# A change to a kernel

A Trainium2 kernel in Tile. Each change is traced through the code before it is run; then its result is given, and at the end why.

## The inputs

From the reference program:

~~~python
D_MODEL = 1024
BATCH = 1
SEQ = 256
DEPTH = 1
CHUNK = 64
Q_BLOCK = 128
HG_HEADS = 8
HG_DK = 128
HG_DV = D_MODEL // HG_HEADS
HG_KW = HG_HEADS * HG_DK
HG_VW = HG_HEADS * HG_DV
FOX_HEADS = 8
FOX_DH = 128
FOX_W = FOX_HEADS * FOX_DH
MEM_LEN = 256
MEM_HEADS = 4
MEM_DH = D_MODEL // MEM_HEADS
D_FF = 2816
N_BRANCH = 2
EPS = 1e-6
IN_SPLITS = [HG_KW, HG_KW, HG_VW, HG_VW, FOX_W, FOX_W, FOX_W, FOX_HEADS, N_BRANCH * D_MODEL]
IN_COLS = sum(IN_SPLITS)
IN_OFFSETS = list(np.cumsum(IN_SPLITS)[:-1])
kernel_name = "hgrn2_fox_macaron_sandwich_hybrid"
_drawn_inputs = setup_inputs
def setup_inputs(seed: int = 0) -> dict:
    key = jax.random.key(seed)
    ks = iter(jax.random.split(key, 40))
    f32 = jnp.float32
    def w(shape, fan_in):
        return jax.random.normal(next(ks), shape, f32) * (fan_in ** -0.5)
    def gain(shape):
        return 1.0 + 0.05 * jax.random.normal(next(ks), shape, f32)
    L, D = DEPTH, D_MODEL
    return {
        "x": jax.random.normal(next(ks), (BATCH, SEQ, D), f32),
        "mem": jax.random.normal(next(ks), (BATCH, MEM_LEN, D), f32),
        "ffn1_pre_g": gain((L, D)),
        "ffn1_w_in": w((L, D, 2 * D_FF), D),
        "ffn1_w_down": w((L, D_FF, D), D_FF),
        "ffn1_post_g": gain((L, D)),
        "mix_pre_g": gain((L, D)),
        "w_in": w((L, D, IN_COLS), D),
        "hg_lb_logits": 0.5 * jax.random.normal(next(ks), (L + 1, HG_HEADS, HG_DK), f32),
        "hg_norm_g": gain((L, HG_VW)),
        "fox_f_bias": 1.0 + 0.5 * jax.random.normal(next(ks), (L, FOX_HEADS), f32),
        "w_branch_a": w((L, HG_VW, D), HG_VW),
        "w_branch_b": w((L, FOX_W, D), FOX_W),
        "b_gate": 0.02 * jax.random.normal(next(ks), (L, N_BRANCH * D), f32),
        "w_out": w((L, D, D), D),
        "mix_post_g": gain((L, D)),
        "mem_pre_g": gain((L, D)),
        "mem_kv_g": gain((L, D)),
        "w_mq": w((L, D, D), D),
        "w_mkv": w((L, D, 2 * D), D),
        "w_mo": w((L, D, D), D),
        "mem_post_g": gain((L, D)),
        "ffn2_pre_g": gain((L, D)),
        "ffn2_w_in": w((L, D, 2 * D_FF), D),
        "ffn2_w_down": w((L, D_FF, D), D_FF),
        "ffn2_post_g": gain((L, D)),
    }
def setup_inputs(seed=0):
    import zlib
    import numpy as np
    out = dict(_drawn_inputs(seed))
    spreads = {}
    factors = {'b_gate': 8.0, 'ffn2_pre_g': 2.951, 'ffn2_post_g': 4.199}
    for name, (base, spread) in spreads.items():
        noise = np.random.default_rng([zlib.crc32(name.encode()), seed]).standard_normal(out[name].shape)
        drawn = base * np.exp(spread * noise) if base else spread * noise
        out[name] = __import__('jax').numpy.asarray(drawn.astype(out[name].dtype))
    for name, factor in factors.items():
        out[name] = (out[name] * factor).astype(out[name].dtype)
    return out
~~~

## The kernel

This version passes the check below. Parts that the changes do not touch are left out, as marked.

~~~python
import math
from contextlib import ExitStack, contextmanager
import concourse.bass as bass
import concourse.tile as tile
from concourse import mybir
from concourse.masks import make_identity
from concourse._compat import with_exitstack
F32 = mybir.dt.float32
F32R = mybir.dt.float32r
I32 = mybir.dt.int32
AF = mybir.ActivationFunctionType
ALU = mybir.AluOpType
AX = mybir.AxisListType
P = 128
D = 1024
T = 256
KB = D // P
D_FF = 2816
FC = 256
GF = 344
NFF = D_FF // FC
EPS = 1e-6
SC_RSTD = 0.375
BIG = 1e30
LEVELS = (0, 1, 2, 4, 8, 16, 32)
STAG = 3
L_ACT = 21
L_F1 = 24
L_IA = 36
L_WO = 28
L_MK = 108
L_MO = 21
L_F2 = 44
L_OA = 20
F_T = (8, 26)
F_O = (27, 42)
L_Y = 16
M_O = (24, 36)
R_AT = (18, 52, 86, 120, 160, 206, 252, 298, 344)
WARM = 8
X_AT = 11
QUADS_1 = (5, 8)
QUADS_2 = (3, 5, 7, 9)
PLAN = {("i_a", 0): 1, ("f_a", 0): 1, ("f_a", 1): 1, ("q_a", 0): 1, ("q_a", 1): 1, ("q_b", 0): 1, ("q_b", 1): 1, ("gates", 1): 1, ("gates", 2): 1, ("br_a", 0): 1, ("br_b", 0): 1, ("br_a", 1): 1, ("br_b", 1): 1, ("w_out", 0): 1, ("mk", 3): 1, ("mq", 1): 1}
_ORDER = [
    ("f1_in", 4 * NFF), ("f1_dn", 2 * NFF),
    ("q_a", 8), ("f_a", 8), ("i_a", 8), ("q_b", 8), ("k_b", 8), ("v_b", 8),
    ("gates", 16), ("br_a", 8), ("br_b", 8), ("w_out", 8),
    ("mk", 8), ("mv", 8), ("mq", 8), ("mo", 8),
    ("f2_in", 4 * NFF), ("f2_dn", 2 * NFF),
]
_AT = {}
_n = 0
for _name, _cnt in _ORDER:
    _AT[_name] = _n
    _n += _cnt
N_UNITS = _n
@with_exitstack
def block_kernel(ctx: ExitStack, tc: tile.TileContext, wts, head_in, gf_in, x_in, mem_in, memT_in, cols, rows, fbias, masks, out):
    nc = tc.nc
    V, S, G, PE = nc.vector, nc.scalar, nc.gpsimd, nc.tensor
    cp = ctx.enter_context(tc.tile_pool(name="consts", bufs=1))
    wp = ctx.enter_context(tc.tile_pool(name="weights", bufs=4))
    mp = ctx.enter_context(tc.tile_pool(name="data", bufs=21))
    sp = ctx.enter_context(tc.tile_pool(name="small", bufs=8))
    dp = ctx.enter_context(tc.tile_pool(name="dram", bufs=1, space=bass.MemoryType.DRAM))
    pp = ctx.enter_context(tc.tile_pool(name="psum", bufs=2, space=bass.MemoryType.PSUM))
    log = []
    def MM(*args, **kw):
        log.append(PE.matmul(*args, **kw).ins)
    @contextmanager
    def after(i):
        with tc.high_priority(), tc.issue_after(log[min(i, len(log) - 1)]):
            yield
    count = [0]
    def nm(s):
        count[0] += 1
        return f"{s}_{count[0]}"
    def m4(shape, dt=F32, n="m"):
        return mp.tile(shape, dt, tag="m4", name=nm(n))
    def s1(n=1, dt=F32, name="s"):
        return sp.tile([P, n], dt, tag=f"s{n}", name=nm(name), bufs=16)
    def acc():
        return pp.tile([P, 512], F32, tag="acc", name=nm("acc"), bufs=4)
    def mm():
        return pp.tile([P, 512], F32, tag="mm", name=nm("mm"), bufs=2)
    def trp():
        return pp.tile([P, 512], F32, tag="tr", name=nm("tr"), bufs=2)
    cache = {}
    loads = []
    def parts_of():
        return [wp.tile([P, D], F32R, tag=t, name=nm(t), bufs=8) for t in ("hi", "lo")]
    def load_split(src, n=512):
        raw = wp.tile([P, D], F32, tag="raw", name=nm("raw"), bufs=4)
        hi, lo = parts_of()
        r, h, l = raw, hi, lo
        if n < 512:
            r, h, l = (p.rearrange("p (k n) -> p k n", k=2)[:, :, :n] for p in (raw, hi, lo))
        loads.append(nc.sync.dma_start(r, src).ins)
        S.copy(h, r)
        V.tensor_tensor(out=l, in0=r, in1=h.bitcast(F32), op=ALU.subtract)
        return hi, lo
    def unit(name, i):
        u = _AT[name] + i
        if u not in cache:
            cache[u] = load_split(wts[u - 4])
        return cache[u]
    def chunk(name, c):
        return [unit(name, 4 * c + i) for i in range(4)]
    def blk(units, kb, n=512):
        hi, lo = units[kb // 2]
        o = (kb % 2) * 512
        return hi[:, o : o + n], lo[:, o : o + n]
    def split(hi, lo, src):
        S.copy(hi, src)
        V.tensor_tensor(out=lo, in0=src, in1=hi.bitcast(F32), op=ALU.subtract)
    class Pair:
        def __init__(self, n=2):
            self.h, self.l = [], []
            for _ in range(n):
                self.more()
        def more(self):
            self.h.append(m4([P, 4, T], F32R, "hT"))
            self.l.append(m4([P, 4, T], F32R, "lT"))
        def hi(self, kb, a=0, b=T):
            return self.h[kb // 4][:, kb % 4, a:b]
        def lo(self, kb, a=0, b=T):
            return self.l[kb // 4][:, kb % 4, a:b]
    def proj_tok(ps, X, units, h, n=512):
        a, b = h * P, h * P + P
        for kb in range(KB):
            wh, wl = blk(units, kb, n)
            MM(ps, X.hi(kb, a, b), wh, start=(kb == 0), stop=False)
            MM(ps, X.hi(kb, a, b), wl, start=False, stop=False)
            MM(ps, X.lo(kb, a, b), wh, start=False, stop=(kb == KB - 1))
    def proj_col(ps, X, units, cb):
        a, b = cb * P, cb * P + P
        for kb in range(KB):
            wh, wl = blk(units, kb)
            MM(ps, wh[:, a:b], X.hi(kb), start=(kb == 0), stop=False)
            MM(ps, wh[:, a:b], X.lo(kb), start=False, stop=False)
            MM(ps, wl[:, a:b], X.hi(kb), start=False, stop=(kb == KB - 1))
    def proj_col2(X, units, cbs):
        ps = mm()
        for j, cb in enumerate(cbs):
            proj_col(ps[:, j * T : (j + 1) * T], X, units, cb)
        return ps.rearrange("p (c t) -> p c t", c=2)
    def bc(a, shape, dim):
        return a.unsqueeze(dim).to_broadcast(shape)
    ones = cp.tile([P, P], F32, name="ones")
    V.memset(ones, 1.0)
    ident = cp.tile([P, P], F32, name="ident")
    make_identity(nc, ident)
    warm = s1(name="warm")
    xs = cp.tile([P, 2, D], F32, name="xs")
    cols_s = cp.tile([P, 64], F32, name="cols_s")
    fb_s = cp.tile([8, 1], F32, name="fb_s")
    masks_s = cp.tile([P, len(LEVELS), 64], I32, name="masks_s")
    junk = cp.tile([P, 512], F32, name="junk")
    G_F1, G_MIX, G_MEM, G_KV, G_F2, G_HG, C_LB = 0, 8, 16, 24, 32, 40, 48
    def rstd_of(s, scaled=True):
# ... lines 162 to 174 left out
        V.scalar_tensor_tensor(out=y, in0=w, scalar=80.0, in1=z, op0=ALU.add, op1=ALU.mult)
        if not scaled:
            return y
        r = s1(name="rstd")
        V.tensor_scalar(out=r, in0=y, scalar1=-SC_RSTD, scalar2=None, op0=ALU.mult)
        return r
    def ssq(dst, src):
        S.activation(junk[:, : src.shape[-1]], src, AF.Square, accum_out=dst)
    def rstd_x(src):
        s = s1(2, name="ss2")
        for j in range(2):
            ssq(s[:, j : j + 1], src[j])
        return rstd_of(s)
    def x_halves(h):
        return [xs[:, h, 0:512], xs[:, h, 512:]]
    def row_of(r2):
        ps = trp()
        for h in range(2):
            dg = sp.tile([P, P], F32, tag="diag", name=nm("diag"), bufs=2)
            V.tensor_scalar(out=dg, in0=ident, scalar1=r2[h], scalar2=None, op0=ALU.mult)
            MM(ps[:, h * P : (h + 1) * P], ones, dg, start=True, stop=True)
        row = sp.tile([P, T], F32, tag="row", name=nm("row"), bufs=2)
        S.copy(row, ps[:, :T])
        return row
    def gain_split(X, kb, src, g, a=0, b=T, first=False):
        gs = cols_s[:, g + kb : g + kb + 1] if isinstance(g, int) else g
        if first:
            V.tensor_scalar(out=X.hi(kb, a, b), in0=src, scalar1=gs, scalar2=None, op0=ALU.mult)
        else:
            S.activation(X.hi(kb, a, b), src, AF.Copy, scale=gs)
        V.scalar_tensor_tensor(out=X.lo(kb, a, b), in0=src, scalar=gs, in1=X.hi(kb, a, b).bitcast(F32), op0=ALU.mult, op1=ALU.subtract)
    def mixed(X, r):
# ... lines 207 to 211 left out
        N = Pair()
# ... lines 213 to 216 left out
        def form(o, x, y, op):
            for q in range(2):
                V.tensor_tensor(out=o[:, 2 * q : 2 * q + 2], in0=x(q), in1=y(q), op=op)
        def of(t):
            return lambda q: t[:, 2 * q : 2 * q + 2]
        def block(h, j):
            return lambda q: full[q][:, :, h * P : h * P + P].rearrange("p (k e) t -> p k e t", e=2)[:, :, j]
# ... lines 224 to 233 left out
    def to_T(X, src, h, g, qs=(0, 1)):
        for q in qs:
            ps = trp()
            for j in range(4):
                kb = 4 * q + j
                PE.transpose(ps[:, j * P : (j + 1) * P], src(kb), ident)
            for j in range(4):
                gain_split(X, 4 * q + j, ps[:, j * P : (j + 1) * P], g, h * P, h * P + P)
    def x_blocks(h):
        return lambda kb: xs[:, h, kb * P : (kb + 1) * P]
    def score_psum():
        return [p[:, a * T : (a + 1) * T] for p in (acc(), acc()) for a in range(2)]
    def load_row(i):
        r = m4([P, D], n="grow")
        nc.sync.dma_start(r, rows[i].partition_broadcast(P))
        return r
    def post(ps, h, grow, factor=1.0, store=False):
        s = s1(2, name="ss2")
        ts = []
        for j in range(2):
            ssq(s[:, j : j + 1], ps[j])
            t = sp.tile([P, 512], F32, tag="z2", name=nm("post"), bufs=3)
# ... lines 256 to 262 left out
    def post_last(ps, h, grow, factor):
        s = s1(2, name="ss2")
        ts = []
        for j in range(2):
# ... lines 267 to 275 left out
            t = sp.tile([P, 512], F32, tag="z2", name=nm("post"), bufs=3)
# ... lines 277 to 293 left out
    def ffn(w_in, w_dn, X, r2, n_tok, i_row, quads, sums, first_half, second_half=None):
# ... lines 295 to 297 left out
        def flush(n):
            if late:
                c = late.pop(0)
                tr = trp()
                trv = tr.rearrange("p (j t) -> p j t", j=2)
                with after(n):
                    for h in range(2):
                        for j in range(2):
                            PE.transpose(trv[:, j, h * P : (h + 1) * P], ats[c, h][:, j * P : (j + 1) * P], ident)
                    split(acts[c][:, 0], acts[c][:, 1], trv)
        mix = []
        def flush_half(c, h, n):
            trv = trp().rearrange("p (j t) -> p j t", j=2)[:, :, :P]
            hs = slice(h * P, h * P + P)
            with after(n):
                for j in range(2):
                    PE.transpose(trv[:, j], ats[c, h][:, j * P : (j + 1) * P], ident)
                split(acts[c][:, 0, :, hs], acts[c][:, 1, :, hs], trv)
        def act_evac(ps, c, h):
            sg = sp.tile([P, FC], F32, tag="c1", name=nm("sg"), bufs=7)
            if mix:
                silu = S.activation(sg, ps[:, :FC], AF.Silu)
            else:
                silu = S.activation(sg, ps[:, :FC], AF.Silu, scale=r2[h])
            if c == NFF - 1 and (c, 1 - h) in ats and not first_half:
                with tc.issue_after(silu.ins):
                    S.activation(warm, ones[:, 0:1], AF.Sqrt)
            a = sp.tile([P, FC], F32, tag="c1", name=nm("at"), bufs=7)
# ... lines 326 to 332 left out
        def quad(c, n_down):
# ... lines 334 to 336 left out
            def two(src):
                hi, lo = (p.rearrange("p (i n) -> p i n", i=2) for p in parts_of())
                split(hi, lo, src)
                return [(hi[:, i], lo[:, i]) for i in range(2)]
            B11, B21 = [], []
            if sums:
# ... lines 343 to 346 left out
                def sum_of(k):
                    W = wp.tile([P, 2, D], F32, tag="wide", name=nm("wide"), bufs=2)
                    for q in range(2):
                        loads.append(nc.sync.dma_start(W[:, q], sums[c][(0, 3, 2, 1)[k], q]).ins)
                    return two(W[:, 0].rearrange("p (i n) -> p i n", i=2)) + two(W[:, 1].rearrange("p (i n) -> p i n", i=2))
                def lower():
                    out = []
                    for q in range(2):
                        u = _AT[w_in] + 4 * c + 2 * q
                        raw = wp.tile([P, D], F32, tag="raw", name=nm("raw"), bufs=4).rearrange("p (i n) -> p i n", i=2)
                        loads.append(nc.sync.dma_start(raw, wts[u : u + 2, :, 512:].rearrange("i p n -> p i n")).ins)
                        out += two(raw)
                    return out
                summed = None
            else:
                wide, made = [], [[], [], []]
                for q in range(2):
                    W = wp.tile([P, 2, 2, 512], F32, tag="wide", name=nm("wide"), bufs=2)
                    raws = []
                    for i in range(2):
                        u = _AT[w_in] + 4 * c + 2 * q + i
                        raw = wp.tile([P, D], F32, tag="raw", name=nm("raw"), bufs=4)
# ... lines 369 to 384 left out
                def sum_of(k):
                    if k != 2:
                        t = made[min(k, 2)]
                        return two(t[0]) + two(t[1])
                    out = []
                    for W in wide:
                        V.tensor_tensor(out=W[:, :, 0], in0=W[:, :, 0], in1=W[:, :, 1], op=ALU.add)
                        out += two(W[:, :, 0])
                    return out
                def lower():
                    return two(wide[0][:, :, 1]) + two(wide[1][:, :, 1])
            T1 = sum_of(0)
            def X(h, j):
                hs = slice(h * P, h * P + P)
                return lambda i: (N.hi(2 * i + j)[:, hs], N.lo(2 * i + j)[:, hs])
            def F(h, l):
                return lambda i: (h[:, i], l[:, i])
            def prod(ps, A, B, i, start, stop=False):
                (ah, al), (bh, bl) = A(i), B[i]
                MM(ps, ah, bh, start=start and i == 0, stop=False, skip_group_check=True)
                MM(ps, ah, bl, start=False, stop=False, skip_group_check=True)
                MM(ps, al, bh, start=False, stop=i == 3, skip_group_check=True)
            def prods(ps, A, B, start, stop=False):
                for i in range(4):
                    prod(ps, A, B, i, start, stop)
            def keep(ps):
                t = sp.tile([P, 512], F32, tag="z2", name=nm("keep"), bufs=3)
                S.copy(t, ps)
                return t
            last = c == NFF - 2
            b1, b2, b3 = mm(), mm(), trp()
            n = len(log)
            for i in range(4):
                prod(b1, X(0, 0), B11, i, True)
                prod(b3, X(0, 1), B21, i, True, True)
            if len(late) == 2:
                flush(n + 4)
                flush(n + L_ACT)
            elif sums:
                flush(n + L_ACT)
            else:
                with tc.issue_after(summed):
                    flush(n + L_ACT)
            p1 = keep(b1)
# ... lines 429 to 433 left out
            w = keep(b1)
            n = len(log)
            down(n_down, 1)
            if last:
                flush_half(c, 0, n)
            T3 = sum_of(2)
# ... lines 440 to 442 left out
            act_evac(v, c + 1, 1)
            n = len(log)
            down(n_down + 1, 0)
            def fourth_product():
                prods(b1, X(1, 1), sum_of(3), False, True)
                act_evac(b1, c, 1)
            def third_product():
                prods(b2, F(s4h, s4l), lower(), False, True)
                V.tensor_tensor(out=w, in0=b2, in1=w, op=ALU.subtract)
                act_evac(w, c + 1, 0)
            down(n_down + 1, 1)
            if last:
                flush_half(c + 1, 1, n + L_ACT)
            if first_half:
                fourth_product()
                third_product()
            else:
                third_product()
                n = len(log)
                fourth_product()
            if last:
                flush_half(c + 1, 0, n + 12)
        def act_tok(c, h):
            ps = mm()
            proj_tok(ps, X, chunk(w_in, c), h)
            act_evac(ps, c, h)
        def act_first(c, bank):
            u = chunk(w_in, c)
            outs = [bank(), bank()]
            for kb in range(KB):
                wh, wl = blk(u, kb)
                for i in range(3):
                    for h in range(2):
                        a, b = h * P, h * P + P
                        x, w = ((X.hi(kb, a, b), wh), (X.lo(kb, a, b), wh), (X.hi(kb, a, b), wl))[i]
                        MM(outs[h], x, w, start=(kb == 0 and i == 0), stop=(kb == KB - 1 and i == 2))
            return outs
        def down(c, h, cols=((0, 512), (512, 1024))):
            act = acts[c]
            hs = slice(h * P, (h + 1) * P)
            for j in range(2):
                wh, wl = unit(w_dn, 2 * c + j)
                ah, al = act[:, 0, j, hs], act[:, 1, j, hs]
                for lo, up in cols:
                    for i, (a, w) in enumerate(((ah, wh), (ah, wl), (al, wh))):
                        MM(accs[h][lo // 512][:, lo % 512 : lo % 512 + up - lo], a, w[:, lo:up], start=(c == 0 and j == 0 and i == 0), stop=(c == (NFF - 2 if h and quads and quads[-1] == NFF - 2 else NFF - 1) and j == 1 and i == 2))
        for c in range(n_tok):
            acts[c] = m4([P, 2, 2, T], F32R, "act")
        for h in range(2):
            m = len(log)
            for c in range(n_tok):
                act_tok(c, h)
            if h == 0 and n_tok:
                second_half(m)
        accs = grow = None
# ... lines 498 to 506 left out
        for c in range(n_tok, NFF):
# ... lines 508 to 513 left out
            acts[c] = m4([P, 2, 2, T], F32R, "act")
            if c == 2 and first_half:
                n = len(log)
                outs = act_first(c, mm)
                for h in range(2):
                    flush(n + L_ACT + 24 * h)
                    act_evac(outs[h], c, h)
            else:
                for h in range(2):
                    n = len(log)
                    act_tok(c, h)
                    if c == 2 or c > NFF - STAG + 1 or c - 2 in quads:
                        flush(n + L_ACT)
            if c == NFF - 1:
                flush(n + L_ACT)
            if quads and c == max(2, quads[0] - 3):
                ready = mixed(X, r2)
            if quads and c == max(2, quads[0] - 2):
                mix.append(ready)
                X = ready[0]
            if grow is None and c >= quads[0] - 1:
                grow = load_row(i_row)
                if first_half:
                    with tc.issue_after(loads[-1]):
                        nc.sync.dma_start(masks_s, masks)
            if accs is None:
                accs = [[acc(), acc()], [acc(), acc()]]
            while done < min(c - 1, NFF - STAG):
                n = len(log)
                for h in range(2):
                    down(done, h)
                if c + 1 not in quads:
                    flush(n + L_ACT)
                done += 1
        left, right = (0, 512), (512, 1024)
        m = len(log)
        if done == NFF - 2:
            for k in (NFF - 2, NFF - 1):
                for cut in (left, right):
                    down(k, 0, (cut,))
            flush_half(NFF - 2, 1, m + L_Y)
        else:
            for cut in (left, right):
                for c in range(done, NFF):
                    down(c, 0, (cut,))
            flush(m + L_ACT)
        post(accs[0], 0, grow, 0.5, not first_half)
        m = len(log)
        ends = (NFF - 1, NFF - 2) if done == NFF - 2 else range(done, NFF)
        if first_half:
            for c in ends:
                down(c, 1)
            first_half(m)
            post(accs[1], 1, grow, 0.5)
        else:
            for cut in (left, right):
                for c in ends:
                    down(c, 1, (cut,))
            post_last(accs[1], 1, grow, 0.5)
    X1 = Pair()
    heads = [wp.tile([P, D], F32, tag="raw", name=nm("head"), bufs=4) for kb in range(4)]
    for _ in range(2):
        wide = wp.tile([P, 2, D], F32, tag="wide", name=nm("head"), bufs=2)
        heads += [wide[:, 0], wide[:, 1]]
    for kb in range(KB):
        loads.append(nc.sync.dma_start(heads[kb][:, : T + 512 + KB], head_in[kb]).ins)
    warm_last = S.activation(warm, ones[:, 0:1], AF.Silu).ins
    wps = trp()
    for _ in range(WARM):
        MM(wps[:, :P], ones, ones, start=True, stop=True)
    lo_last = warm_last
    for kb in range(KB):
        if kb % 2 == 0:
            cache[_AT["f1_in"] + kb // 2] = parts_of()
        hi, lo = (p[:, kb % 2 * 512 : kb % 2 * 512 + 512] for p in cache[_AT["f1_in"] + kb // 2])
        w = heads[kb][:, T : T + 512]
        with tc.issue_after(lo_last):
            S.copy(hi, w)
        gain_split(X1, kb, heads[kb][:, :T], heads[kb][:, T + 512 + kb : T + 512 + kb + 1], first=kb == 0)
        lo_last = V.tensor_tensor(out=lo, in0=w, in1=hi.bitcast(F32), op=ALU.subtract).ins
    def norm_1():
        with tc.issue_after(loads[X_AT]):
            for h in range(2):
                nc.sync.dma_start(xs[:, h], x_in[:, h])
        with tc.issue_after(loads[-1]):
            nc.sync.dma_start(cols_s, cols)
            nc.sync.dma_start(fb_s, fbias)
        return [rstd_x(x_halves(h)) for h in range(2)]
    X2 = Pair(0)
    r2 = [None, None]
    def half(X, r, h, g, *ms):
        for i, m in enumerate(ms):
            with after(m):
                to_T(X, x_blocks(h), h, g, (i,) if len(ms) == 2 else (0, 1))
        r[h] = rstd_x(x_halves(h))
    def first(m):
        X2.more()
        X2.more()
        half(X2, r2, 0, G_MIX, m + L_F1)
    ffn("f1_in", "f1_dn", X1, norm_1, 0, 0, QUADS_1, None, first)
    sums = {c: dp.tile([4, 2, P, D], F32, name=f"sums_{c}") for c in QUADS_2}
    steps = [(c, q, i) for c in QUADS_2 for q in range(2) for i in range(2)]
    slots = []
    def load_step():
        if len(slots) < len(steps):
            c, q, i = steps[len(slots)]
            W = wp.tile([P, 2, 2, 512], F32, tag="wide", name=nm("wide"), bufs=2)
            for e in range(2):
                G.dma_start(W[:, e].rearrange("p j n -> p (j n)"), wts[_AT["f2_in"] + 4 * (c + e - 1) + 2 * q + i])
            slots.append(W)
    n_made = [0]
    def make_sums(n=1):
        for _ in range(n):
            if n_made[0] == len(steps):
                return
            c, q, i = steps[n_made[0]]
            W = slots[n_made[0]]
            n_made[0] += 1
            for out_, a_, b_ in ((W[:, 0, 0], W[:, 0, 0], W[:, 1, 0]), (W[:, 1, 0], W[:, 1, 0], W[:, 1, 1]), (W[:, 1, 1], W[:, 0, 0], W[:, 1, 1]), (W[:, 0, 1], W[:, 1, 1], W[:, 0, 1])):
                V.tensor_tensor(out=out_, in0=a_, in1=b_, op=ALU.add)
            for e in range(2):
                G.dma_start(sums[c][2 * e : 2 * e + 2, q, :, i * 512 : i * 512 + 512].rearrange("k p n -> p k n"), W[:, e])
            load_step()
    def at(name, c=0):
        make_sums(PLAN.get((name, c), 0))
    for _ in range(2):
        load_step()
    iv = [m4([P, 2, 512], n="iv") for _ in range(2)]
    for h in range(2):
        m = len(log)
        for c in range(2):
            ps = mm()
            proj_tok(ps, X2, chunk("i_a", c), h)
            iv_last = S.activation(iv[c][:, h, :], ps, AF.Copy, scale=r2[h]).ins
        if h == 0:
            half(X2, r2, 1, G_MIX, m + L_IA)
        at("i_a", h)
    row2 = row_of(r2)
    lbv = cp.tile([P, 8], F32, name="lbv")
    olb = cp.tile([P, 8], F32, name="olb")
    l2 = cols_s[:, C_LB : C_LB + 16].rearrange("p (i h) -> p i h", i=2)
    lmx = s1(8, name="lmx")
    V.tensor_tensor(out=lmx, in0=l2[:, 0], in1=l2[:, 1], op=ALU.max)
    le = s1(16, name="le")
    V.tensor_tensor(out=le.rearrange("p (i h) -> p i h", i=2), in0=l2, in1=bc(lmx, [P, 2, 8], 1), op=ALU.subtract)
    with tc.issue_after(iv_last):
        S.activation(le, le, AF.Exp)
    lsum = s1(8, name="lsum")
    V.tensor_tensor(out=lsum, in0=le[:, 0:8], in1=le[:, 8:16], op=ALU.add)
    V.reciprocal(lsum, lsum)
    V.tensor_tensor(out=lbv, in0=le[:, 0:8], in1=lsum, op=ALU.mult)
    V.tensor_scalar(out=olb, in0=lbv, scalar1=-1.0, scalar2=1.0, op0=ALU.mult, op1=ALU.add)
    fT, kT_, qT_ = [], [], []
    for c in range(2):
        u = chunk("f_a", c)
        f, k = m4([P, 4, T], n="f"), m4([P, 4, T], n="k")
        for j in range(2):
            js = slice(2 * j, 2 * j + 2)
            ps = proj_col2(X2, u, (2 * j, 2 * j + 1))
            f_last = V.tensor_tensor(out=f[:, js], in0=ps, in1=bc(row2, [P, 2, T], 1), op=ALU.mult).ins
            S.activation(f[:, js], f[:, js], AF.Sigmoid)
            for i in (2 * j, 2 * j + 1):
                hd = 4 * c + i
                V.tensor_scalar(out=f[:, i], in0=f[:, i], scalar1=olb[:, hd : hd + 1], scalar2=lbv[:, hd : hd + 1], op0=ALU.mult, op1=ALU.add)
        V.tensor_scalar(out=k, in0=f, scalar1=-1.0, scalar2=1.0, op0=ALU.mult, op1=ALU.add)
        fT.append(f)
        kT_.append(k)
        at("f_a", c)
    for c in range(2):
        u = chunk("q_a", c)
        q = m4([P, 4, T], n="q")
        for j in range(2):
            js = slice(2 * j, 2 * j + 2)
            ps = proj_col2(X2, u, (2 * j, 2 * j + 1))
            z = sp.tile([P, 2, T], F32, tag="z2", name=nm("z2"), bufs=3)
            V.tensor_tensor(out=z, in0=ps, in1=bc(row2, [P, 2, T], 1), op=ALU.mult)
            S.activation(q[:, js], z, AF.Sigmoid)
            V.tensor_tensor(out=q[:, js], in0=q[:, js], in1=z, op=ALU.mult)
        qT_.append(q)
        at("q_a", c)
    masks32 = cp.tile([P, len(LEVELS) - 1, 32], I32, name="masks32")
    with tc.issue_after(f_last):
        V.tensor_tensor(out=masks32, in0=masks_s[:, : len(LEVELS) - 1, 0:32], in1=masks_s[:, : len(LEVELS) - 1, 32:64], op=ALU.bitwise_or)
    def odd(a, m):
        return a.rearrange("p (n i m) -> p n i m", i=2, m=m)[:, :, 1] if m else a
    def odd_even(g, m):
        Qv = qT_[g].rearrange("p h t -> p (h t)").rearrange("p (a i m) -> p a i m", i=2, m=m)[:, :, 1]
        Kv = kT_[g].rearrange("p h t -> p (h t)").rearrange("p (a i m) -> p a i m", i=2, m=m)[:, :, 0]
        return Qv, Kv
    class Rec:
        def __init__(self, g):
            self.g, self.f = g, fT[g]
            self.aux = m4([P, D], n="aux")
            self.ATd = self.aux[:, 256:512]
            self.T = [self.aux[:, 512:], sp.tile([P, T], F32, tag="tq", name=nm("tq"), bufs=2)]
            G.memset(self.ATd, 0.0)
            self.AT = self.f.rearrange("p h t -> p (h t)").rearrange("p (h b t) -> p h b t", h=4, b=2)
            self.cur = self.f.rearrange("p h t -> p (h t)")
            self.li = 0
        def products(self, m):
            K, Q = kT_[self.g], qT_[self.g]
            self.ps = acc()
            if m < 32:
                w = 16 if m else 32
                for i in range(4):
                    for b in range(2):
                        for k in range(4):
                            t0, o = 128 * b + 32 * k, (i * 2 + b) * w
                            MM(self.ps[32 * k : 32 * k + 32, o : o + w], K[:, i, t0 : t0 + 32], odd(Q[:, i, t0 : t0 + 32], m), start=True, stop=True, tile_position=(0, 32 * k))
            elif m == 32:
                for i in range(4):
                    for b in range(2):
                        for c in range(2):
                            t0, o = 128 * b + 64 * c, (i * 2 + b) * 32
                            MM(self.ps[64 * c : 64 * c + 32, o : o + 32], K[:, i, t0 : t0 + 32], Q[:, i, t0 + 32 : t0 + 64], start=True, stop=True, tile_position=(0, 64 * c))
            elif m == 64:
                for i in range(4):
                    for b in range(2):
                        t0 = 128 * b
                        MM(self.ps[64 * b : 64 * b + 64, i * 64 : i * 64 + 64], K[:, i, t0 : t0 + 64], Q[:, i, t0 + 64 : t0 + 128], start=True, stop=True)
            else:
                for i in range(4):
                    MM(self.ps[:, i * P : (i + 1) * P], K[:, i, 0:128], Q[:, i, 128:256], start=True, stop=True)
        def grow(self, m):
            K, Q = kT_[self.g], qT_[self.g]
# ... lines 739 to 772 left out
    recs = [Rec(0), Rec(1)]
    r0 = len(log)
    Gt = [m4([P, D], n="G") for _ in range(2)]
    zf = [s1(8, name="zf") for _ in range(2)]
    for c in range(3):
        u = [load_split(gf_in[4 * c + i], GF) for i in range(4)]
        n = min(GF, D - c * GF)
        for h in range(2):
            ps = mm()
            proj_tok(ps[:, :GF], X2, u, h, GF)
            sg = sp.tile([P, 512], F32, tag="z2", name=nm("z2"), bufs=3)[:, :n]
# ... lines 784 to 787 left out
    fz = sp.tile([8, T], F32, tag="fz", name="fz", bufs=1)
    fa = sp.tile([8, T], F32, tag="fa", name="fa", bufs=1)
    cc = sp.tile([8, T], F32, tag="fz", name="cc", bufs=1)
    cd = dp.tile([8, T], F32, name="cd")
    def forget(m):
        pf = trp()
        with after(m):
            for h in range(2):
                PE.transpose(pf[0:8, h * P : (h + 1) * P], zf[h], ident)
        V.tensor_scalar(out=fz, in0=pf[0:8, :T], scalar1=fb_s, scalar2=None, op0=ALU.add)
        V.scalar_tensor_tensor(out=fa, in0=fz, scalar=-1.0, in1=fz, op0=ALU.mult, op1=ALU.max)
        with tc.issue_after(sig_last):
            S.activation(fa, fa, AF.Exp, scale=-1.0)
        S.activation(fa, fa, AF.Ln, bias=1.0)
# ... lines 802 to 805 left out
    for c in range(2):
        for name, lst, sc in (("k_b", kb_, 1.0), ("q_b", qb_, 1.0 / math.sqrt(128.0))):
            u = chunk(name, c)
            t = m4([P, 4, T], n=name)
            m = len(log)
            for j in range(2):
                ps = proj_col2(X2, u, (2 * j, 2 * j + 1))
# ... lines 813 to 815 left out
            at(name, c)
            if c == 0 and name == "k_b":
                forget(m + 30)
    for li, m in enumerate(LEVELS + (64, 128)):
        with after(r0 + R_AT[li]):
            for r in recs:
                r.products(m)
# ... lines 823 to 826 left out
                r.keep(m, li)
    ATs, A128s = [r.AT for r in recs], [r.A128 for r in recs]
    OA = Pair()
    for h in range(2):
        ps = [acc(), acc()]
        for hd in range(8):
            g, i = hd // 4, hd % 4
            isl = slice(i * P, (i + 1) * P)
            o = ps[g][:, isl]
            MM(o, ATs[g][:, i, h, :], iv[g][:, h, isl], start=True, stop=(h == 0))
            if h == 1:
                MM(o, A128s[g][:, i, :], iv[g][:, 0, isl], start=False, stop=True)
        r = rstd_x(ps)
        for j in range(2):
            V.scalar_tensor_tensor(out=Gt[h][:, j * 512 : (j + 1) * 512], in0=ps[j], scalar=r, in1=Gt[h][:, j * 512 : (j + 1) * 512], op0=ALU.mult, op1=ALU.mult)
    cbc = m4([P, 8, P], n="cbc")
    G.dma_start(cbc, cd[:, 0:P].partition_broadcast(P))
    cbm = []
    for g in range(2):
        t = m4([P, 4, T], n="cbm")
        G.dma_start(t, cd[4 * g : 4 * g + 4, :].partition_broadcast(P))
        tv = t.rearrange("p h (b s) -> p (h b) s", b=2)
        G.affine_select(out=tv, in_=tv, pattern=[[0, 8], [-1, P]], compare_op=ALU.is_ge, fill=BIG, base=0, channel_multiplier=1)
        cbm.append(t)
    ct = s1(16, name="ct")
    pc = trp()
    for h in range(2):
        PE.transpose(pc[:, h * 8 : h * 8 + 8], cc[:, h * P : (h + 1) * P], ident[0:8, 0:8])
    V.tensor_copy(ct, pc[:, :16])
    ps_, pT0s, pT1s = {}, [], []
    def fox_scores(g):
        k, q = kb_[g], qb_[g]
        for h in range(2):
            ns = P * (h + 1)
            if h == 0:
                pv = trp().rearrange("p (i s) -> p i s", i=4)
                pv = [pv[:, i] for i in range(4)]
                p = sp.tile([P, 4, P], F32, tag="z2", name=nm("p0"), bufs=3)
            else:
                pv = score_psum()
                p = m4([P, 4, T], n="p1")
            mx, sm = s1(4, name="mx"), s1(4, name="sm")
            for i in range(4):
                MM(pv[i], q[:, i, h * P : (h + 1) * P], k[:, i, :ns], start=True, stop=True)
            for i in range(4):
                hd = 4 * g + i
                c1 = ct[:, h * 8 + hd : h * 8 + hd + 1]
                if h == 1:
                    V.scalar_tensor_tensor(out=p[:, i, 0:P], in0=pv[i][:, 0:P], scalar=c1, in1=cbc[:, hd], op0=ALU.add, op1=ALU.subtract)
                ds_ = slice(h * P, (h + 1) * P)
                V.scalar_tensor_tensor(out=p[:, i, ds_], in0=pv[i][:, ds_], scalar=c1, in1=cbm[g][:, i, ds_], op0=ALU.add, op1=ALU.subtract)
            V.tensor_reduce(out=mx, in_=p, axis=AX.X, op=ALU.max, negate=True)
            for i in range(4):
                S.activation(p[:, i], p[:, i], AF.Exp, bias=mx[:, i : i + 1], accum_out=sm[:, i : i + 1])
            V.reciprocal(sm, sm)
            V.tensor_tensor(out=p, in0=p, in1=bc(sm, [P, 4, ns], 2), op=ALU.mult)
            ps_[g, h] = p
    def fox_pT(g):
        pT0 = m4([P, 4, T], n="pT0")
        pT1 = sp.tile([P, 4, P], F32, tag="pT1", name=nm("pT1"), bufs=1)
        for h in range(2):
            for b in range(h + 1):
                tr = trp()
                for i in range(4):
                    PE.transpose(tr[:, i * P : (i + 1) * P], ps_[g, h][:, i, b * P : (b + 1) * P], ident)
                trv = tr.rearrange("p (i s) -> p i s", i=4)
                if b == 0:
                    S.copy(pT0[:, :, h * P : (h + 1) * P], trv)
                else:
                    V.tensor_copy(pT1, trv)
        pT0s.append(pT0)
        pT1s.append(pT1)
    OB = Pair(0)
    def fox_out(g):
        v, pT0, pT1 = vb_[g], pT0s[g], pT1s[g]
        OB.more()
        for j in range(2):
            po = acc()
            for a in range(2):
                i = 2 * j + a
                isl = slice(i * P, (i + 1) * P)
                MM(po[:, a * T : (a + 1) * T], v[:, 0, isl], pT0[:, i], start=True, stop=False)
                MM(po[:, a * T + P : (a + 1) * T], v[:, 1, isl], pT1[:, i], start=False, stop=True)
            i2 = slice(2 * j, 2 * j + 2)
            split(OB.h[g][:, i2], OB.l[g][:, i2], po.rearrange("p (a t) -> p a t", a=2))
    fox_scores(0)
    fox_scores(1)
    for c in range(2):
        u = chunk("v_b", c)
        t = m4([P, 2, 512], n="v_b")
        for h in range(2):
            ps = mm()
            proj_tok(ps, X2, u, h)
            S.activation(t[:, h, :], ps, AF.Copy, scale=r2[h])
        vb_.append(t)
        at("v_b", c)
    for h in range(2):
        with after(len(log) - L_OA * (2 - h)):
            to_T(OA, lambda kb: Gt[h][:, kb * P : (kb + 1) * P], h, G_HG)
    zs = []
    brows = []
    def gates(c):
        u = chunk("gates", c)
        z = m4([P, 2, 512], n="zg")
        if c == 0:
            brows.append(wp.tile([P, 4, 512], F32, tag="wide", name=nm("brow"), bufs=2))
        brow = brows[0][:, c]
        with tc.issue_after(loads[-1]):
            nc.sync.dma_start(brow, rows[4 + c // 2, c % 2 * 512 : c % 2 * 512 + 512].partition_broadcast(P))
        for h in range(2):
            ps = mm()
            proj_tok(ps, X2, u, h)
            V.scalar_tensor_tensor(out=z[:, h], in0=ps, scalar=r2[h], in1=brow, op0=ALU.mult, op1=ALU.add)
        zs.append(z)
        at("gates", c)
    m = len(log)
    gates(0)
    for g in range(2):
        with after(m + F_T[g]):
            fox_pT(g)
        with after(m + F_O[g]):
            fox_out(g)
    memT_s = [m4([P, 4, T], n="memT") for _ in range(2)]
    for j in range(2):
        nc.sync.dma_start(memT_s[j], memT_in[:, 4 * j : 4 * j + 4, :])
    M = Pair()
    for kb in range(KB):
        gain_split(M, kb, memT_s[kb // 4][:, kb % 4, :], G_KV)
    rm = []
    for h in range(2):
        ms = m4([P, D], n="ms")
        nc.sync.dma_start(ms, mem_in[:, h])
        rm.append(rstd_x([ms[:, 0:512], ms[:, 512:]]))
    for c in range(1, 4):
        gates(c)
    for c in (0, 2, 1, 3):
        S.activation(zs[c], zs[c], AF.Sigmoid)
    g2 = load_row(1)
    Y = Pair()
    def y_T(c, h, m):
        tr = trp()
        with after(m):
            for i in range(4):
                PE.transpose(tr[:, i * P : (i + 1) * P], zs[c][:, h, i * P : (i + 1) * P], ident)
            hs = slice(h * P, (h + 1) * P)
            split(Y.h[c][:, :, hs], Y.l[c][:, :, hs], tr.rearrange("p (i t) -> p i t", i=4))
    for c in range(2):
        for name, X, zc in (("br_a", OA, c), ("br_b", OB, 2 + c)):
            u = chunk(name, c)
            for h in range(2):
                z = zs[zc][:, h]
                m = len(log)
                ps = mm()
                proj_tok(ps, X, u, h)
                if zc != c and h == 1:
                    y_T(c, 0, m + L_Y)
                if zc == c and h == 0 and c:
                    y_T(c - 1, 1, m + L_Y)
                V.tensor_tensor(out=z, in0=ps, in1=z, op=ALU.mult)
                if zc != c:
                    za = zs[c][:, h]
                    V.tensor_tensor(out=za, in0=za, in1=z, op=ALU.add)
            at(name, c)
    def rows_proj(ps, X, name, h, kbs, cols=(0, 1)):
        a, b = h * P, h * P + P
        for kb in kbs:
            wh, wl = unit(name, kb)
            for n in cols:
                ns = slice(n * 512, (n + 1) * 512)
                for i, (xx, w) in enumerate(((X.hi(kb, a, b), wh), (X.hi(kb, a, b), wl), (X.lo(kb, a, b), wh))):
                    MM(ps[n], xx, w[:, ns], start=(kb == 0 and i == 0), stop=(kb == KB - 1 and i == 2))
    X3 = Pair()
    r3 = [None, None]
    po = [[acc(), acc()], [acc(), acc()]]
    m = len(log)
    for h in range(2):
        rows_proj(po[h], Y, "w_out", h, range(0, 4))
        if h == 0:
            y_T(1, 1, m + L_Y)
    at("w_out", 0)
    rowm = row_of(rm)
    rows_proj(po[0], Y, "w_out", 0, range(4, 8))
    post(po[0], 0, g2)
    m = len(log)
    rows_proj(po[1], Y, "w_out", 1, range(4, 8))
    post(po[1], 1, g2)
    KM, QM, VM = Pair(0), Pair(0), Pair(0)
    m = len(log)
    for c in range(2):
        u = chunk("mk", c)
        KM.more()
        for j in range(2):
            js = slice(2 * j, 2 * j + 2)
            ps = proj_col2(M, u, (2 * j, 2 * j + 1))
            t = sp.tile([P, 2, T], F32, tag="z2", name=nm("km"), bufs=3)
            V.tensor_tensor(out=t, in0=ps, in1=bc(rowm, [P, 2, T], 1), op=ALU.mult)
            split(KM.h[c][:, js], KM.l[c][:, js], t)
            at("mk", 2 * c + j)
            if j == 0:
                half(X3, r3, c, G_MEM, m + (L_WO, L_MK)[c], m + (L_WO, L_MK)[c] + 16)
    for c in range(2):
        u = chunk("mq", c)
        QM.more()
        for j in range(2):
            js = slice(2 * j, 2 * j + 2)
            ps = proj_col2(X3, u, (2 * j, 2 * j + 1))
            split(QM.h[c][:, js], QM.l[c][:, js], ps)
        at("mq", c)
    def mem_v(c):
        u = chunk("mv", c)
        VM.more()
        for h in range(2):
            ps = mm()
            proj_tok(ps, M, u, h)
            vh = VM.h[c].rearrange("p a t -> p (a t)")[:, h * 512 : (h + 1) * 512]
            vl = VM.l[c].rearrange("p a t -> p (a t)")[:, h * 512 : (h + 1) * 512]
            S.activation(vh, ps, AF.Copy, scale=rm[h])
            V.scalar_tensor_tensor(out=vl, in0=ps, scalar=rm[h], in1=vh.bitcast(F32), op0=ALU.mult, op1=ALU.subtract)
    mem_v(0)
    pT = Pair()
    for h in range(2):
        a, b = h * P, (h + 1) * P
        sc = s1(name="sc")
        V.tensor_scalar(out=sc, in0=r3[h], scalar1=1.0 / 16.0, scalar2=None, op0=ALU.mult)
        pv = score_psum()
        for i in range(4):
            for j in range(2):
                kb = 2 * i + j
                MM(pv[i], QM.hi(kb, a, b), KM.hi(kb), start=(j == 0), stop=False)
                MM(pv[i], QM.hi(kb, a, b), KM.lo(kb), start=False, stop=False)
                MM(pv[i], QM.lo(kb, a, b), KM.hi(kb), start=False, stop=(j == 1))
        mx, sm = s1(4, name="mx"), s1(4, name="sm")
        for i in range(4):
            V.tensor_reduce(out=mx[:, i : i + 1], in_=pv[i], axis=AX.X, op=ALU.max, negate=True)
        V.tensor_scalar(out=mx, in0=mx, scalar1=sc, scalar2=None, op0=ALU.mult)
        p = m4([P, 4, T], n="pm")
        for i in range(4):
            S.activation(p[:, i], pv[i], AF.Exp, bias=mx[:, i : i + 1], scale=sc, accum_out=sm[:, i : i + 1])
# ... lines 1065 to 1072 left out
    AO = Pair()
# ... lines 1074 to 1086 left out
    at("mv", 0)
    m = len(log)
    mem_v(1)
    at("mv", 1)
    for i in range(2):
        with after(m + M_O[i]):
            mem_out(i)
    for i in range(2, 4):
# ... lines 1095 to 1103 left out
    post(po[0], 0, g3)
    m = len(log)
    rows_proj(po[1], AO, "mo", 1, range(3, KB))
    half(X4, r4, 0, G_F2, m + L_MO)
    post(po[1], 1, g3)
    def second(m):
        half(X4, r4, 1, G_F2, m + L_F2)
    ffn("f2_in", "f2_dn", X4, r4, 2, 3, QUADS_2, sums, None, second)
def _layout(inputs):
# ... lines 1113 to 1115 left out
    def by_cols(w):
        n = w.shape[1] // 512
        return w.reshape(4, 2, P, n, 512).transpose(3, 0, 2, 1, 4).reshape(n * 4, P, D)
    def ff_cols(w):
        w = w.reshape(4, 2, P, 2, NFF, FC).transpose(4, 0, 2, 1, 3, 5)
        return w.reshape(NFF * 4, P, D)
    def by_rows(w):
        return w.reshape(-1, P, D)
    wi = a["w_in"][0]
    names = ("q_a", "f_a", "i_a", "g_a", "q_b", "k_b", "v_b")
    parts = {n: by_cols(wi[:, i * D : (i + 1) * D]) for i, n in enumerate(names)}
    gf = np.concatenate([wi[:, 3 * D : 4 * D], wi[:, 7 * D : 7 * D + 8]], axis=1)
    gf = gf.reshape(4, 2, P, 3, GF).transpose(3, 0, 2, 1, 4).reshape(12, P, 2, GF)
    parts["gates"] = by_cols(wi[:, 7 * D + 8 :])
    parts["br_a"] = by_cols(a["w_branch_a"][0])
    parts["br_b"] = by_cols(a["w_branch_b"][0])
    parts["w_out"] = by_rows(a["w_out"][0])
    parts["mk"] = by_cols(a["w_mkv"][0][:, :D])
    parts["mv"] = by_cols(a["w_mkv"][0][:, D:])
    parts["mq"] = by_cols(a["w_mq"][0])
    parts["mo"] = by_rows(a["w_mo"][0])
    for f in ("1", "2"):
# ... lines 1138 to 1140 left out
    def nat(x):
        return x[0].reshape(2, P, D).transpose(1, 0, 2)
    def tra(x):
        return x[0].T.reshape(KB, P, T).transpose(1, 0, 2)
    def col(v):
        return v.reshape(-1, P).T
# ... lines 1147 to 1167 left out
def kernel(**inputs):
# ... lines 1169 to 1172 left out
    for name, a in _layout(inputs).items():
        arrays[f"in_{name}_dram"] = a
        args.append(nc.dram_tensor(f"in_{name}_dram", a.shape, mybir.dt.from_np(a.dtype), kind="ExternalInput").ap())
    args.append(nc.dram_tensor("out_0_dram", (T, D), F32, kind="ExternalOutput").ap())
    with tile.TileContext(nc) as tc:
        block_kernel(tc, *args)
    r = _run(nc, [arrays], core_ids=[0])
    return r.results[0]["out_0_dram"].reshape(1, T, D)
~~~

## The check

Each version is built for the chip and then run in the instruction-level simulator with its race detector on. The run must end, and the outputs must be finite and agree with the reference within bounds. A version can fail by a data race, a semaphore race, a deadlock, NaN or inf, wrong values, a read of memory that it has not written, or a refusal by the build. The simulator fills memory that was never written with NaN and refuses most reads of bytes that still belong to an earlier tile. Tile gives a tile its slot at its first write; tiles of one tag take their slots in the order in which the code first writes them, while other ready work may be reordered; a deadlock over slots is found when the kernel is built. The race detector takes semaphore waits and drains, with what follows from them, as order. Queue order serves between TensorE's matmuls and transposes, except in the row-tile case below; on another engine it does not order a compute instruction's write after an earlier compute instruction's read, whatever the distance. It also counts as data races, when nothing orders them, two engines on one PSUM bank and 32-partition quadrant, reads included; two matmuls from different row tiles of one tiling mode into one bank and quadrant; and two Pool instructions in which different Q7 cores both read or both write the same 16 partitions, the cores being counted from each operand's start partition. A wait on an engine's compute instruction covers its earlier compute instructions. Most reads of SBUF or PSUM bytes last written under another tensor's name are refused, padding included.

## Change 1, to the kernel above

~~~diff
--- before.py
+++ after.py
@@ -41,7 +41,8 @@
 X_AT = 11
 QUADS_1 = (5, 8)
 QUADS_2 = (3, 5, 7, 9)
-PLAN = {("i_a", 0): 1, ("f_a", 0): 1, ("f_a", 1): 1, ("q_a", 0): 1, ("q_a", 1): 1, ("q_b", 0): 1, ("q_b", 1): 1, ("gates", 1): 1, ("gates", 2): 1, ("br_a", 0): 1, ("br_b", 0): 1, ("br_a", 1): 1, ("br_b", 1): 1, ("w_out", 0): 1, ("mk", 3): 1, ("mq", 1): 1}
+FIRST_PART = 7
+PLAN = {("i_a", 0): 1, ("f_a", 0): 1, ("f_a", 1): 1, ("q_a", 0): 1, ("q_a", 1): 1, ("q_b", 0): 1, ("q_b", 1): 1, ("gates", 1): 0, ("gates", 2): 1, ("br_a", 0): 1, ("br_b", 0): 1, ("br_a", 1): 1, ("br_b", 1): 1, ("w_out", 0): 1, ("mk", 1): 1, ("mk", 3): 1, ("mq", 1): 1}
 _ORDER = [
     ("f1_in", 4 * NFF), ("f1_dn", 2 * NFF),
     ("q_a", 8), ("f_a", 8), ("i_a", 8), ("q_b", 8), ("k_b", 8), ("v_b", 8),
@@ -614,8 +615,9 @@
     sums = {c: dp.tile([4, 2, P, D], F32, name=f"sums_{c}") for c in QUADS_2}
     steps = [(c, q, i) for c in QUADS_2 for q in range(2) for i in range(2)]
     slots = []
+    brows = []
     def load_step():
-        if len(slots) < len(steps):
+        if len(slots) < len(steps) and not (len(slots) >= FIRST_PART and not brows):
             c, q, i = steps[len(slots)]
             W = wp.tile([P, 2, 2, 512], F32, tag="wide", name=nm("wide"), bufs=2)
             for e in range(2):
@@ -635,7 +637,10 @@
                 G.dma_start(sums[c][2 * e : 2 * e + 2, q, :, i * 512 : i * 512 + 512].rearrange("k p n -> p k n"), W[:, e])
             load_step()
     def at(name, c=0):
-        make_sums(PLAN.get((name, c), 0))
+        if PLAN.get((name, c), 0):
+            last = next(i for i in reversed(nc.cur_bb.bb.instructions) if i.engine == mybir.EngineType.DVE)
+            with tc.issue_after(last):
+                make_sums(PLAN[name, c])
     for _ in range(2):
         load_step()
     iv = [m4([P, 2, 512], n="iv") for _ in range(2)]
@@ -924,7 +929,6 @@
         with after(len(log) - L_OA * (2 - h)):
             to_T(OA, lambda kb: Gt[h][:, kb * P : (kb + 1) * P], h, G_HG)
     zs = []
-    brows = []
     def gates(c):
         u = chunk("gates", c)
         z = m4([P, 2, 512], n="zg")
@@ -941,6 +945,7 @@
         at("gates", c)
     m = len(log)
     gates(0)
+    load_step()
     for g in range(2):
         with after(m + F_T[g]):
             fox_pT(g)
@@ -961,6 +966,7 @@
         gates(c)
     for c in (0, 2, 1, 3):
         S.activation(zs[c], zs[c], AF.Sigmoid)
+    load_step()
     g2 = load_row(1)
     Y = Pair()
     def y_T(c, h, m):
~~~

### Trace

1. Hunks in order.
 - Constants: `FIRST_PART = 7` is new. In `PLAN`, `("gates", 1)` goes from 1 to 0 and `("mk", 1): 1` is added.
 - `brows = []` moves up beside `slots`. `load_step` gains a guard that stops it at 7 slots until `brows` is filled. This touches tag `wide` (bufs=2).
 - `at` looks up the last DVE instruction in the current block and puts `make_sums` under `tc.issue_after(last)`.
 - The old `brows = []` is removed.
 - `load_step()` is added after `gates(0)`.
 - `load_step()` is added after the four Sigmoids on `zs`.

2. Does the plan still make every sum? `steps` has 4·2·2 = 16 entries. The new plan gives i_a 1, f_a 2, q_a 2 and q_b 2, which is 7. gates 2 makes 8, four br calls make 12, w_out 13, mk 1 makes 14, mk 3 makes 15 and mq 1 makes 16. The call `at("mk", 2 * c + j)` produces 1 at c=0, j=1, so the new key is reached. All 16 steps are traced before `ffn("f2_in", ...)`, so each `sums[c]` has all its pieces.

3. Can `slots[n_made[0]]` run past the list?
 - Two initial loads give length 2. Steps 0 to 4 (i_a 0 through q_a 1) each load one, giving 7.
 - At q_b 0, step 5 runs; the guard sees 7 >= 7 with `brows` empty and skips the load. At q_b 1, step 6 uses `slots[6]` and skips again.
 - `gates(0)` appends to `brows`, and the added call loads W7 (length 8). `at("gates", 1)` gets 0 and does nothing.
 - At gates 2, step 7 uses `slots[7]` and loads W8 (length 9). The second added call loads W9 (length 10).
 - br_a 0 uses W8 and loads W10, and so on. w_out uses W12 and loads W14; mk 1 uses W13 and loads W15. mk 3 and mq 1 use W14 and W15; the list is full.
 The index always stays below the length.

4. Can the two `wide` slots lock? The order of first writes is W0 to W6, brow, W7, W8, W9, ..., W15, then the second ffn's tiles.
 - brow needs W5 or W6 free. Those are freed by steps 5 and 6 and their stores, which are pinned only after q_b's own Vector work; that work never reads brow.
 - W7 takes the other of those slots, after brow's first write. That write waits for `loads[-1]`, a gates weight load that needs nothing from W7.
 - W8 takes W7's slot after step 7, or brow's after `gates(3)`. If brow's, its load waits for the reads in `gates(3)`, which need brow's fourth DMA on sync and the projections, and nothing from W8. If W7's, step 7 is pinned after the last Vector instruction of `gates(2)`, which needs only `brow[:, 2]`.
 - W9 takes the other slot. Steps 8 and 9 come later and read only W8 and W9.
 Each release therefore rests on work traced before the tile that wants it; no cycle forms.

5. Does the pin itself create a cycle or drop a wait? `last` was traced before the block, so the edge points backward. It covers only the four Vector adds; the Pool DMAs in the block are on another engine and get none. The edge is NoSync, so is any data dependence hidden by it? At every call the last printed Vector instruction touches z, q, k, statistics or a split product, not W; at gates 2 it reads brow, a separate live tile. At q_b the last line may be among lines left out, and it cannot name a W held in `slots`. The waits between DMA load, adds and stores remain those Tile derives.

6. Is the lookup legal? `at` is first called after many Vector instructions, so `next` finds one, provided the block holds traced instructions in `nc.cur_bb.bb.instructions`. The Trainium skill does not say; this is builder behaviour that the printed lines cannot settle. `mx`, `ps` and other names are not shadowed, since `last` is local to `at`.

7. Who reads `brows`? `load_step` and `gates` both close over the one list now set before the first `load_step`. No second list resets it. The brow columns are still written by DMA before each `scalar_tensor_tensor` that reads them.

8. Values: the four adds keep their order and operands, and the `sums` store indices are unchanged. No shape, bank, engine or pool size changes, so space and operand rules are as they were.

9. Weighing: the riskiest new access is W7's load into a two-slot tag beside the live brow. `len(slots) >= FIRST_PART and not brows` closes it by leaving both slots free for brow and W7. The remaining doubt is the instruction lookup. The forecast is a pass.

Verdict before the run: it passes the check (chance of passing: 86 in 100).

### Result

The version passed the check.

## Why change 1 passed

A near version deadlocked:

~~~text
DeadlockException: Deadlock detected!
Tile brow_759_4313 (needed by I-4314, InstDMACopy from kernel.py::938) is waiting for a slot of tag 'wide' of pool 'weights' (bufs=2); all of that tag's slots are held by wide_613_3103, wide_644_3366.
Tile tr_766_4381 (needed by I-4382, InstMatmult from kernel.py::894) is waiting for a slot of tag 'tr' of pool 'psum' (bufs=2); all of that tag's slots are held by tr_764_4369, tr_765_4375.
Tile mm_819_4531 (needed by I-4532, InstMatmult from kernel.py::70) is waiting for a slot of tag 'mm' of pool 'psum' (bufs=2); all of that tag's slots are held by mm_760_4315, mm_761_4341.
[cut]
~~~

From that version to this one:

~~~diff
--- before.py
+++ after.py
@@ -42,5 +42,6 @@
 QUADS_1 = (5, 8)
 QUADS_2 = (3, 5, 7, 9)
-PLAN = {("i_a", 0): 1, ("f_a", 0): 1, ("f_a", 1): 1, ("q_a", 0): 1, ("q_a", 1): 1, ("q_b", 0): 1, ("q_b", 1): 1, ("gates", 1): 1, ("gates", 2): 1, ("br_a", 0): 1, ("br_b", 0): 1, ("br_a", 1): 1, ("br_b", 1): 1, ("w_out", 0): 1, ("mk", 3): 1, ("mq", 1): 1}
+FIRST_PART = 7
+PLAN = {("i_a", 0): 1, ("f_a", 0): 1, ("f_a", 1): 1, ("q_a", 0): 1, ("q_a", 1): 1, ("q_b", 0): 1, ("q_b", 1): 1, ("gates", 1): 0, ("gates", 2): 1, ("br_a", 0): 1, ("br_b", 0): 1, ("br_a", 1): 1, ("br_b", 1): 1, ("w_out", 0): 1, ("mk", 1): 1, ("mk", 3): 1, ("mq", 1): 1}
 _ORDER = [
     ("f1_in", 4 * NFF), ("f1_dn", 2 * NFF),
@@ -615,6 +616,7 @@
     steps = [(c, q, i) for c in QUADS_2 for q in range(2) for i in range(2)]
     slots = []
+    brows = []
     def load_step():
-        if len(slots) < len(steps):
+        if len(slots) < len(steps) and not (len(slots) >= FIRST_PART and not brows):
             c, q, i = steps[len(slots)]
             W = wp.tile([P, 2, 2, 512], F32, tag="wide", name=nm("wide"), bufs=2)
@@ -928,5 +930,4 @@
             to_T(OA, lambda kb: Gt[h][:, kb * P : (kb + 1) * P], h, G_HG)
     zs = []
-    brows = []
     def gates(c):
         u = chunk("gates", c)
@@ -945,4 +946,5 @@
     m = len(log)
     gates(0)
+    load_step()
     for g in range(2):
         with after(m + F_T[g]):
@@ -965,4 +967,5 @@
     for c in (0, 2, 1, 3):
         S.activation(zs[c], zs[c], AF.Sigmoid)
+    load_step()
     g2 = load_row(1)
     Y = Pair()
~~~

The weak place is tag `wide` (bufs=2), where `brow` competes with the W tiles. The deciding rule, from the message and the check text, is that tiles of one tag are first written in code order and each needs a free slot.

In the near version seven sums precede `gates(0)`, so `load_step` had made W0 to W8. `brow` then waited while "all of that tag's slots are held by wide_613_3103, wide_644_3366", which are W7 and W8: the message gives no step numbers, but first writes follow code order and these are the last two made before `brow`. W7 is freed by step 7 at `("gates", 1)`, which `tc.issue_after(last)` puts behind that call's `scalar_tensor_tensor`, a reader of `brow`. W8 is freed by step 8 at `("gates", 2)`, pinned in the same way. `brow` waits for one of the two, and both releases wait for `brow`. The `tr` and `mm` waits are likely followers.

`not (len(slots) >= FIRST_PART and not brows)` stops loading at seven, so W5 and W6 are the last holders before `brow`. Steps 5 and 6 free them, pinned only behind the `q_b` work. The `load_step()` after `gates(0)` then supplies W7, which step 7 at `("gates", 2)` reads.

The first kernel had the same load order but no pin: the adds of step 7 could run before `gates(1)`. The deadlock gave no program, so nothing reached a chip.

The trace in hindsight. The forecast was right. Step 4 decided it: `brow` follows W6, and its slot comes from steps 5 and 6, whose pins never read `brow`. Step 3's list lengths recount correctly: 7 before `brow`, 8 after `gates(0)`, 10 after the Sigmoids, 16 at the end. Only the closing sentence of step 4 is too wide: if W8 took the slot of `brow`, the release would rest on the reads in `gates(3)`, which are traced after the load of W8. Those reads need nothing from W8, as the step itself says, so its conclusion stands.

Step 5 met left-out lines at `q_b` and said so. Step 6 left the instruction lookup open as builder behaviour; the pass settles that it works here.

To carry over. When prefetched tiles share a tag with another tile and their consumers are pinned behind earlier instructions, list the first writes in code order and check that no slot's release is pinned behind a reader of the tile waiting for that slot.
